# Sharing the final normalisation of the last two output tiles with the scalar and Pool engines, and a later place for the first state-read matmuls in each retention head

A Trainium2 kernel in raw Bass, reviewed for correctness before it was run.

## The reference

~~~python
import jax, jax.numpy as jnp
from jax import lax
import numpy as np
D_MODEL = 1024
BATCH = 1
SEQ = 512
DEPTH = 2
DEC_BATCH = 8
DEC_SEQ = 8
PAST_LEN = 4096
PAGE_SIZE = 128
N_META = 16
RET_HEADS = 4
RET_DK = 256
RET_DV = 512
RET_QK = RET_HEADS * RET_DK
RET_V = RET_HEADS * RET_DV
CHUNK = 128
ROPE_BASE = 10000.0
LRU_WIDTH = 1536
LRU_BLOCKS = 16
LRU_BLOCK = LRU_WIDTH // LRU_BLOCKS
CONV_W = 4
LRU_C = 8.0
EPS = 1e-6
SPLIT_IDX = (RET_QK,
             2 * RET_QK,
             2 * RET_QK + RET_V,
             2 * RET_QK + 2 * RET_V,
             2 * RET_QK + 2 * RET_V + LRU_WIDTH,
             2 * RET_QK + 2 * RET_V + 2 * LRU_WIDTH,
             2 * RET_QK + 2 * RET_V + 2 * LRU_WIDTH + D_MODEL)
IN_COLS = 2 * RET_QK + 2 * RET_V + 2 * LRU_WIDTH + 2 * D_MODEL
kernel_name = "hybrid_retention_rglru_meta_step"
def rmsnorm(x, g):
    xf = x.astype(jnp.float32)
    y = xf * lax.rsqrt(jnp.mean(xf * xf, axis=-1, keepdims=True) + EPS)
    return (y * g.astype(jnp.float32)).astype(x.dtype)
def rope(x, pos):
    half = x.shape[-1] // 2
    inv = ROPE_BASE ** (-jnp.arange(half, dtype=jnp.float32) / half)
    ang = pos.astype(jnp.float32)[:, None] * inv[None, :]
    cos = jnp.cos(ang)[None, :, None, :]
    sin = jnp.sin(ang)[None, :, None, :]
    xf = x.astype(jnp.float32)
    x1, x2 = xf[..., :half], xf[..., half:]
    return jnp.concatenate([x1 * cos - x2 * sin, x2 * cos + x1 * sin], axis=-1)
def retention_log_gamma():
    return jnp.log1p(-(2.0 ** (-5.0 - jnp.arange(RET_HEADS, dtype=jnp.float32))))
def retention_chunk(q, k, v, S, log_g):
    L = q.shape[1]
    idx = jnp.arange(L, dtype=jnp.float32)
    diff = idx[:, None] - idx[None, :]
    decay = jnp.where((diff >= 0)[None], jnp.exp(log_g[:, None, None] * jnp.maximum(diff, 0.0)[None]), 0.0)
    scores = jnp.einsum('blhd,bmhd->bhlm', q, k) * decay[None]
    inner = jnp.einsum('bhlm,bmhe->blhe', scores, v)
    cross_decay = jnp.exp(log_g[None, :] * (idx[:, None] + 1.0))
    cross = jnp.einsum('blhd,bhde->blhe', q, S) * cross_decay[None, :, :, None]
    state_decay = jnp.exp(log_g[None, :] * (L - 1.0 - idx)[:, None])
    S_new = jnp.exp(log_g * L)[None, :, None, None] * S + jnp.einsum(
        'blhd,blhe->bhde', k * state_decay[None, :, :, None], v)
    return inner + cross, S_new
def retention_prompt(q, k, v, log_g):
    B = q.shape[0]
    S0 = jnp.zeros((B, RET_HEADS, RET_DK, RET_DV), jnp.float32)
    o_meta, S = retention_chunk(q[:, :N_META], k[:, :N_META], v[:, :N_META], S0, log_g)
    def to_chunks(t):
        t = t[:, N_META:]
        n = t.shape[1] // CHUNK
        return t.reshape((B, n, CHUNK) + t.shape[2:]).swapaxes(0, 1)
    def body(S_c, qkv):
        qc, kc, vc = qkv
        o, S_n = retention_chunk(qc, kc, vc, S_c, log_g)
        return S_n, o
    S, o = lax.scan(body, S, (to_chunks(q), to_chunks(k), to_chunks(v)))
    o = o.swapaxes(0, 1).reshape(B, -1, RET_HEADS, RET_DV)
    return jnp.concatenate([o_meta, o], axis=1), S
def group_norm(o, g):
    mu = jnp.mean(o, axis=-1, keepdims=True)
    var = jnp.mean(jnp.square(o - mu), axis=-1, keepdims=True)
    y = (o - mu) * lax.rsqrt(var + EPS)
    B, L = o.shape[0], o.shape[1]
    return y.reshape(B, L, RET_V) * g.astype(jnp.float32)
def causal_conv(xb, buf, w, b):
    L = xb.shape[1]
    xp = jnp.concatenate([buf.astype(xb.dtype), xb], axis=1)
    y = b + sum(xp[:, j:j + L] * w[j] for j in range(CONV_W))
    return y, xp[:, -(CONV_W - 1):]
def rglru(xc, h0, w_r, b_r, w_i, b_i, lam):
    B, L, W = xc.shape
    xf = xc.astype(jnp.float32)
    xblk = xf.reshape(B, L, LRU_BLOCKS, LRU_BLOCK)
    r = jax.nn.sigmoid(jnp.einsum('blnc,ncd->blnd', xblk, w_r.astype(jnp.float32)).reshape(B, L, W) + b_r.astype(jnp.float32))
    i = jax.nn.sigmoid(jnp.einsum('blnc,ncd->blnd', xblk, w_i.astype(jnp.float32)).reshape(B, L, W) + b_i.astype(jnp.float32))
    log_a = -LRU_C * r * jax.nn.softplus(-lam.astype(jnp.float32))
    a = jnp.exp(log_a)
    bterm = jnp.sqrt(-jnp.expm1(2.0 * log_a)) * (i * xf)
    bterm = bterm.at[:, 0].add(a[:, 0] * h0.astype(jnp.float32))
    def comb(left, right):
        a1, b1 = left
        a2, b2 = right
        return a1 * a2, a2 * b1 + b2
    _, h = lax.associative_scan(comb, (a, bterm), axis=1)
    return h, h[:, -1]
def mixer_layer(x, pos, S0, conv_buf, h0, is_prompt, ln_g, w_in, cw, cb, w_r, b_r, w_i, b_i, lam, gn_g, w_a, w_b, w_o):
    B, L, _ = x.shape
    xn = rmsnorm(x, ln_g)
    proj = xn @ w_in
    q, k, v, z_a, x_b, z_b, g_a, g_b = jnp.split(proj, SPLIT_IDX, axis=-1)
    q = rope(q.reshape(B, L, RET_HEADS, RET_DK), pos)
    k = rope(k.reshape(B, L, RET_HEADS, RET_DK), pos) * (RET_DK ** -0.5)
    v = v.reshape(B, L, RET_HEADS, RET_DV).astype(jnp.float32)
    log_g = retention_log_gamma()
    if is_prompt:
        ret, S_new = retention_prompt(q, k, v, log_g)
    else:
        ret, S_new = retention_chunk(q, k, v, S0.astype(jnp.float32), log_g)
    o_a = group_norm(ret, gn_g).astype(x.dtype) * jax.nn.silu(z_a)
    xc, conv_new = causal_conv(x_b, conv_buf, cw, cb)
    h, h_last = rglru(xc, h0, w_r, b_r, w_i, b_i, lam)
    o_b = h.astype(x.dtype) * jax.nn.silu(z_b)
    merged = jax.nn.sigmoid(g_a) * (o_a @ w_a) + jax.nn.sigmoid(g_b) * (o_b @ w_b)
    return x + merged @ w_o, S_new, conv_new, h_last
def setup_inputs(seed: int = 0) -> dict:
    key = jax.random.key(seed)
    ks = jax.random.split(key, 24)
    f32 = jnp.float32
    a0 = jax.random.uniform(ks[12], (DEPTH, LRU_WIDTH), f32, 0.9, 0.999)
    return {
        "x_prompt": jax.random.normal(ks[0], (BATCH, SEQ, D_MODEL), f32),
        "x_sample": jax.random.normal(ks[1], (DEC_BATCH, DEC_SEQ, D_MODEL), f32),
        "state_ret": 0.3 * jax.random.normal(ks[2], (DEPTH, DEC_BATCH, RET_HEADS, RET_DK, RET_DV), f32),
        "state_conv": jax.random.normal(ks[3], (DEPTH, DEC_BATCH, CONV_W - 1, LRU_WIDTH), f32),
        "state_rglru": 0.5 * jax.random.normal(ks[4], (DEPTH, DEC_BATCH, LRU_WIDTH), f32),
        "meta_tokens": jax.random.normal(ks[5], (N_META, D_MODEL), f32),
        "ln_gain": 1.0 + 0.02 * jax.random.normal(ks[6], (DEPTH, D_MODEL), f32),
        "w_in": jax.random.normal(ks[7], (DEPTH, D_MODEL, IN_COLS), f32) * D_MODEL ** -0.5,
        "conv_w": jax.random.normal(ks[8], (DEPTH, CONV_W, LRU_WIDTH), f32) * CONV_W ** -0.5,
        "conv_b": 0.01 * jax.random.normal(ks[9], (DEPTH, LRU_WIDTH), f32),
        "w_r": jax.random.normal(ks[10], (DEPTH, LRU_BLOCKS, LRU_BLOCK, LRU_BLOCK), f32) * LRU_BLOCK ** -0.5,
        "b_r": 0.01 * jax.random.normal(ks[11], (DEPTH, LRU_WIDTH), f32),
        "w_i": jax.random.normal(ks[13], (DEPTH, LRU_BLOCKS, LRU_BLOCK, LRU_BLOCK), f32) * LRU_BLOCK ** -0.5,
        "b_i": 0.01 * jax.random.normal(ks[14], (DEPTH, LRU_WIDTH), f32),
        "lru_lambda": jnp.log(a0) - jnp.log1p(-a0),
        "gn_gain": 1.0 + 0.02 * jax.random.normal(ks[15], (DEPTH, RET_V), f32),
        "w_a": jax.random.normal(ks[16], (DEPTH, RET_V, D_MODEL), f32) * RET_V ** -0.5,
        "w_b": jax.random.normal(ks[17], (DEPTH, LRU_WIDTH, D_MODEL), f32) * LRU_WIDTH ** -0.5,
        "w_o": jax.random.normal(ks[18], (DEPTH, D_MODEL, D_MODEL), f32) * D_MODEL ** -0.5,
        "final_gain": 1.0 + 0.02 * jax.random.normal(ks[19], (D_MODEL,), f32),
    }
def reference(x_prompt, x_sample, state_ret, state_conv, state_rglru, meta_tokens, ln_gain, w_in, conv_w, conv_b,
              w_r, b_r, w_i, b_i, lru_lambda, gn_gain, w_a, w_b, w_o, final_gain):
    B = x_prompt.shape[0]
    meta = jnp.broadcast_to(meta_tokens.astype(x_prompt.dtype)[None], (B, N_META, D_MODEL))
    xp = jnp.concatenate([meta, x_prompt], axis=1)
    pos_p = jnp.arange(xp.shape[1], dtype=jnp.int32)
    xs = x_sample
    pos_s = PAST_LEN + jnp.arange(xs.shape[1], dtype=jnp.int32)
    ret_p, conv_p, h_p, ret_s, conv_s, h_s = [], [], [], [], [], []
    for l in range(DEPTH):
        params = (ln_gain[l], w_in[l], conv_w[l], conv_b[l], w_r[l], b_r[l], w_i[l], b_i[l], lru_lambda[l],
                  gn_gain[l], w_a[l], w_b[l], w_o[l])
        xp, S_pl, c_pl, h_pl = mixer_layer(
            xp, pos_p, None, jnp.zeros((B, CONV_W - 1, LRU_WIDTH), xp.dtype),
            jnp.zeros((B, LRU_WIDTH), jnp.float32), True, *params)
        xs, S_sl, c_sl, h_sl = mixer_layer(
            xs, pos_s, state_ret[l], state_conv[l], state_rglru[l], False, *params)
        ret_p.append(S_pl); conv_p.append(c_pl); h_p.append(h_pl)
        ret_s.append(S_sl); conv_s.append(c_sl); h_s.append(h_sl)
    y_prompt = rmsnorm(xp, final_gain)[:, N_META:]
    y_sample = rmsnorm(xs, final_gain)
    return (y_prompt, y_sample,
            jnp.stack(ret_p), jnp.stack(conv_p), jnp.stack(h_p),
            jnp.stack(ret_s), jnp.stack(conv_s), jnp.stack(h_s))
_drawn_inputs = setup_inputs
def setup_inputs(seed=0):
    import zlib
    import numpy as np
    out = dict(_drawn_inputs(seed))
    spreads = {}
    factors = {'b_r': 23.056, 'b_i': 8.0, 'gn_gain': 6.314, 'final_gain': 8.029}
    for name, (base, spread) in spreads.items():
        noise = np.random.default_rng([zlib.crc32(name.encode()), seed]).standard_normal(out[name].shape)
        drawn = base * np.exp(spread * noise) if base else spread * noise
        out[name] = __import__('jax').numpy.asarray(drawn.astype(out[name].dtype))
    for name, factor in factors.items():
        out[name] = (out[name] * factor).astype(out[name].dtype)
    return out
~~~

## The kernel before

This version passed the check below.

Parts that the change does not touch are left out, as marked.

~~~python
import concourse.bass as bass
from concourse import mybir
from contextlib import ExitStack
import numpy as np
D_MODEL, DEPTH, SEQ, N_META = 1024, 2, 512, 16
DEC_BATCH, DEC_SEQ, PAST_LEN = 8, 8, 4096
HEADS, DK, DV = 4, 256, 512
LRU, LRU_BLOCK, CONV_W, LRU_C = 1536, 96, 4, 8.0
EPS, ROPE_BASE = 1e-6, 10000.0
P = 128
TP = N_META + SEQ
TS = DEC_BATCH * DEC_SEQ
T = TP + TS
HALF = T // 2
HALVES = ((0, HALF), (HALF, T))
KT = D_MODEL // P
LT = LRU // P
GROUPS = 4
TB = 5
TAIL = T - 4 * P
TAILP = TP - 4 * P
BLK = [P, P, P, P, TAIL]
RING = 4
AHEAD = 3
S_RING = 4
PAIRS = ((0, 0), (0, 1), (1, 0), (1, 1), (1, 2), (2, 1), (2, 2))
GATE_ROWS = (((0, 0, 96),), ((0, 96, 128), (1, 0, 64)), ((1, 64, 128), (2, 0, 32)), ((2, 0, 128),))
GATE_RECTS = ((1, 0, 96, 128, 96, 128), (1, 2, 96, 128, 0, 64), (1, 1, 0, 64, 96, 128), (1, 3, 0, 64, 0, 64),
              (2, 3, 64, 128, 64, 128), (2, 5, 64, 128, 0, 32), (2, 4, 0, 32, 64, 128), (2, 6, 0, 32, 0, 32),
              (0, 0, 0, 128, 0, 128), (3, 6, 0, 128, 0, 128))
SCORE_JOBS = (((0, 0, 256, 0),), ((0, 256, 512, 0),), ((1, 0, 384, 0),), ((2, 0, 256, 0),),
              ((3, 0, 128, 0), (4, 0, TAIL, 128)))
KEY_BLOCKS = ((0, 1), (2, 3), (4,))
STACK = 4
QUAD = 32
PAIRED = 2
GROWS = 4
GREW = 2 * PAIRED + 2 * STACK
ORDER = (0, 2, 5, 7, 1, 3, 4, 6)
RAW = 4
VALUE_ORDER = (4, 0, 1, 2, 3)
def cut(l):
    first = N_META if l == DEPTH - 1 else 0
    return ((first, (first + T) // 2), ((first + T) // 2, T))
# ... lines 45 to 50 left out
PARTS = len(pieces(0))
SC_OFF = (0, 512, 896, 1152, 1280)
SC_W = 1280 + P
ROWS = 32
XPAD = TP + 3 + DEC_BATCH * (DEC_SEQ + 3)
C_COS, C_SIN = 0, T
C_D4 = 2 * T
C_KD = C_D4 + HEADS * TAIL
C_GQ = C_KD + HEADS * TB
C_G8 = C_GQ + HEADS * DEC_SEQ
C_QT = C_G8 + HEADS
C_ID = C_QT + HEADS * TAILP
C_W = C_ID + P
L_LN, L_GN = 0, KT
L_CW = L_GN + HEADS * 4
L_CB = L_CW + LT * CONV_W
L_BR = L_CB + LT
L_BI = L_BR + LT
L_LAM = L_BI + LT
L_CST = L_LAM + LT
L_H0 = L_CST + LT * DEC_BATCH * 3
L_W = L_H0 + LT * DEC_BATCH
SEQS = 1 + DEC_BATCH
def constants():
# ... lines 75 to 78 left out
    pos = np.concatenate([np.arange(TP), np.tile(PAST_LEN + np.arange(DEC_SEQ), DEC_BATCH)]).astype(np.float32)
# ... lines 80 to 163 left out
UNITS = DEPTH * UNITS_LAYER
def trunk(nc, x_in, w_units, gate_w, packs, final_gain, consts, decay, state_ret,
          y_out, ret_p, ret_s, conv_out, h_out):
    f32, f32r = mybir.dt.float32, mybir.dt.float32r
    ALU, ACT = mybir.AluOpType, mybir.ActivationFunctionType
    MUL, ADD, SUB = ALU.mult, ALU.add, ALU.subtract
    ds = bass.ds
    ctx = ExitStack()
    with ctx:
# ... lines 173 to 208 left out
        R = place([("qk", [P, 4, T], f32), ("qk_hi", [P, 4, T], f32r), ("vo", [P, TB * 512], f32),
# ... lines 210 to 256 left out
        trig = alias("trig", R["sc"][0], [P, 2, T])
        rstd = alias("rstd", R["sc_hi"][0] + (SC_W - T) * 4, [P, T])
        assert 2 * T <= SC_W
        xnf = alias("xnf", R["zz"][0] + 2 * T * 4, [P, 2, T])
        rot_k = alias("rot_k", R["kst"][0], [P, 2, T])
        assert R["kst"][0] + 2 * T * 4 <= R["kst3"][0]
        yT = alias("yT", Lr["xpad"][0], [P, KT, T])
        cos, sin = cst[:, C_COS:C_COS + T], cst[:, C_SIN:C_SIN + T]
        ident = cst[:, C_ID:C_ID + P]
        x_scr = nc.dram_tensor("x_scr", [DEPTH - 1, P, KT * T], f32, kind="Internal").ap()
        k_scr = nc.dram_tensor("k_scr", [TAIL // 8, STACK, 8, DK], f32, kind="Internal").ap()
        v_scr = nc.dram_tensor("v_scr", [TAIL // 8, STACK, 8, DV], f32, kind="Internal").ap()
        pair = [ctx.enter_context(nc.psum_tensor(f"bank{i}", [P, 2 * 512], f32)) for i in range(RING // 2)]
        pair += [ctx.enter_context(nc.psum_tensor(n, [P, 2 * 512], f32)) for n in ("sums", "last")]
# ... lines 271 to 277 left out
        def sem(name):
            return ctx.enter_context(nc.semaphore(name))
# ... lines 280 to 299 left out
        zt_ready, ktok_ready, vtok_ready, sc_ready = (sem(n) for n in (
            "zt_ready", "ktok_ready", "vtok_ready", "sc_ready"))
        oraw_ready, o_last_full, var_ready, rsd_ready, on_ready = (sem(n) for n in (
            "oraw_ready", "o_last_full", "var_ready", "rsd_ready", "on_ready"))
        s_in = [sem(f"s_in{i}") for i in range(S_RING)]
        s_out = [sem(f"s_out{i}") for i in range(S_RING)]
        s_upd, sp_ready, sp_out = sem("s_upd"), sem("sp_ready"), sem("sp_out")
        spx_hi, spx_lo, tail_full, tail_ready = sem("spx_hi"), sem("spx_lo"), sem("tail_full"), sem("tail_ready")
        grown_full, grown_free = sem("grown_full"), sem("grown_free")
        oa_ready, oah_ready, oal_ready, r_done, ret_stored = (sem(n) for n in (
            "oa_ready", "oah_ready", "oal_ready", "r_done", "ret_stored"))
        gwh_ready, gwl_ready, xch_ready, xcl_ready = (sem(n) for n in (
            "gwh_ready", "gwl_ready", "xch_ready", "xcl_ready"))
        gw_free, gw_in = sem("gw_free"), [sem("gw_in0"), sem("gw_in1")]
        xb_ready, xc_ready, zlt_ready, i_ready, at_ready, sqrt_ready, ob_ready = (sem(n) for n in (
            "xb_ready", "xc_ready", "zlt_ready", "i_ready", "at_ready", "sqrt_ready", "ob_ready"))
        gate_free, mix_in = sem("gate_free"), [sem("mix_in0"), sem("mix_in1")]
        lru_left = sem("lru_left")
        lru_out, obh_ready, obl_ready = sem("lru_out"), sem("obh_ready"), sem("obl_ready")
        ga_ready, ga_used, gb_ready = sem("ga_ready"), sem("ga_used"), sem("gb_ready")
        mg_ready, mgh_ready, mgl_ready = sem("mg_ready"), sem("mgh_ready"), sem("mgl_ready")
        y_ready, y_stored, passed = sem("y_ready"), sem("y_stored"), sem("passed")
        def wait_job(eng, ph, l, it, name):
            p = PH[ph]
            if p.ends[name]:
                eng.wait_ge(unit_done, l * UNITS_LAYER + it * p.units + (p.unit0 + p.nth[name]))
            else:
                eng.wait_ge(psum_full, l * FULL_LAYER + it * p.full + (p.full0 + p.nth[name]))
        def apart(eng):
            eng.sem_inc(passed, 1)
        def psum_of(ph, name):
            return bank[PH[ph].index[name] % RING]
        def freed(ph, name):
            return bank_free[PH[ph].index[name] % RING]
        def wait_bank(eng, ph, l, it, name):
            p = PH[ph]
            n = p.index[name]
            eng.wait_ge(bank_free[n % RING], l * (JOBS_LAYER // RING) + it * (p.count // RING)
                        + ((p.job0 + n) // RING + 1))
        GROUP = [2] + [4] * DEPTH
        NORM_AT = {1: (0, 1), 2: (2, 3), 3: (4, 5), 4: (6,), 5: (7,)}
        def buffer(n, k):
            return k // 2 % 2 if GROUP[n] == 2 else k % 2
# ... lines 343 to 352 left out
        def split_hi(act, ph, l, it, i):
# ... lines 354 to 357 left out
            act.wait_ge(unit_in[n % RING], arrived(l * UNITS_LAYER + it * p.units + p.unit0 + n))
            act.activation(w_hi[:, n % RING, :], w_raw[:, n % RING, :], ACT.Copy).then_inc(unit_hi, 1)
        def split_lo(dve, ph, l, it, i):
            p = PH[ph]
# ... lines 362 to 369 left out
        def _(sp):
            def load_x(k):
                sp.dma_start(acc[:, k:k + 2, :].rearrange("p k t -> p (k t)"), x_in[:, k * T:(k + 2) * T])\
                    .then_inc(x_init[k // 2], 16)
            def load_unit(i):
                sp.dma_start(w_raw[:, i, :], w_units[i]).then_inc(unit_in[i], 16)
            sp.dma_start(lp[:, 0:KT], packs[0][:, 0:KT]).then_inc(gain_in, 16)
            load_x(0)
            load_unit(0)
# ... lines 379 to 381 left out
            load_unit(1)
            sp.dma_start(cst[:, 0:C_D4], consts[:, 0:C_D4]).then_inc(trig_in, 16)
            load_unit(2)
            sp.dma_start(cst[:, C_D4:C_W], consts[:, C_D4:C_W]).then_inc(const_in, 16)
            load_unit(3)
            sp.dma_start(fgain[:, :], final_gain).then_inc(const_in, 16)
            sp.wait_ge(zero_ready, 1)
            sp.dma_start(k_scr[:, 3], kst3[0:TAIL, :].bitcast(f32)).then_inc(scr_in, 16)
            for n in range(2):
                sp.dma_start(v_scr[:, 3, :, n * DK:n * DK + DK], kst3[0:TAIL, :].bitcast(f32)).then_inc(scr_in, 16)
            def key_rows(hh):
                sp.wait_ge(ktok_ready, hh + 1)
                if hh:
                    sp.wait_ge(st_in, hh * 64)
                for n, src in enumerate((ktok_hi, ktok_lo, ktok_hi)):
                    sp.dma_start(k_scr[:, n], src[0:TAIL, 4, :].bitcast(f32)).then_inc(scr_in, 16)
            def key_stack(hh):
                sp.wait_ge(scr_in, 48 + hh * 96 + 48)
                sp.dma_start(kst[:, :, :].bitcast(f32), stacked(k_scr)).then_inc(st_in, 16)
                sp.dma_start(kst3[0:STACK * TAILP, :].bitcast(f32), k_scr[0:2].rearrange("s p r e -> (s p r) e"))\
                    .then_inc(st_in, 16)
            def value_stack(hh):
                sp.wait_ge(v_tail_ready, hh + 1)
                for n, src in enumerate((vtok_hi, vtok_hi, vtok_lo)):
                    sp.dma_start(v_scr[:, n], src[0:TAIL, 4, :].bitcast(f32)).then_inc(scr_in, 16)
                sp.wait_ge(scr_in, 48 + hh * 96 + 96)
                sp.dma_start(vst[:, :, :].bitcast(f32), stacked(v_scr)).then_inc(st_in, 16)
                sp.dma_start(vst3[0:STACK * TAILP, :].bitcast(f32), v_scr[0:2].rearrange("s p r e -> (s p r) e"))\
                    .then_inc(st_in, 16)
            def stacked(scr):
                return scr[2:10].rearrange("(g q) p r e -> (q p r) g e", g=2)
            for u in range(RING, UNITS):
                l, at = u // UNITS_LAYER, u % UNITS_LAYER
                sp.wait_ge(unit_done, u + 1 - RING)
                if is_value(u):
                    n = at % 16 - 4
                    for i in range(2):
                        k = 2 * n + i
                        sp.dma_start(w_raw[:, u % RING, i * DV:i * DV + DV].rearrange("p (c w) -> p c w", c=4),
                                     w_units[u - n:u - n + 4, :, k * P:k * P + P].rearrange("c p w -> p c w"))\
                            .then_inc(unit_in[u % RING], 16)
                else:
                    sp.dma_start(w_raw[:, u % RING, :], w_units[u]).then_inc(unit_in[u % RING], 16)
                if at < HEADS * 16:
                    hh = l * HEADS + at // 16
                    if at % 16 == 9:
                        key_rows(hh)
                    elif at % 16 == 10:
                        key_stack(hh)
                        value_stack(hh)
            for n, (a, b) in enumerate(cut(DEPTH - 1)):
                for k in range(0, KT, 2):
                    sp.wait_ge(y_ready, n * KT + k + 2)
                    sp.dma_start(y_out.rearrange("p (k t) -> p k t", k=KT)[:, k:k + 2, a:b], yT[:, k:k + 2, a:b])\
                        .then_inc(y_stored, 16)
            sp.wait_ge(y_stored, 16 * KT)
        @block.gpsimd
        def _(pool):
            pool.memset(ones[:, :], 1.0)
            pool.memset(eps[:, :], EPS)
            pool.memset(minus_half[:, 0:TB], -0.5)
            pool.drain().then_inc(ones_ready, 1)
            pool.dma_start(lp[:, KT:L_W], packs[0][:, KT:L_W]).then_inc(lp_in, 16)
            pool.dma_start(dec[:, :], decay[0]).then_inc(dec_in, 16)
            def power(tiles, rows, n):
                pool.wait_ge(var_ready, n)
                pool.tensor_tensor(rstd_gn[0:rows, tiles], mv[0:rows, tiles, 1], minus_half[0:rows, tiles],
                                   ALU.pow).then_inc(rsd_ready, 1)
            for l in range(0, DEPTH):
                if l >= 1:
                    pool.wait_ge(x_ready, l * KT)
                pool.memset(qz[:, :, :], 0.0).then_inc(qz_clear, 1)
                pool.memset(kst3[:, :].bitcast(f32), 0.0)
                pool.drain().then_inc(zero_ready, 1)
# ... lines 456 to 529 left out
                load_gates(1)
                mixes(0)
                load_gates(2)
                mixes(1)
                load_gates(3)
                mixes(2)
                mixes(3)
                pool.wait_ge(ob_ready, l * LT + LT)
                apart(pool)
                pool.dma_start(xT[:, :, :].rearrange("p k t -> p (k t)"), x_in if l == 0 else x_scr[l - 1])\
                    .then_inc(x_again, 16)
                pool.dma_start(lp[:, :], packs[ds(l + 1, 1)].rearrange("o p w -> (o p) w")).then_inc(lp_in, 16)
                pool.dma_start(conv_out[ds(l, 1)].rearrange("o p w -> (o p) w"),
                               conv_new[:, :, :, :].rearrange("p a b c -> p (a b c)")).then_inc(lru_out, 16)
                pool.dma_start(h_out[ds(l, 1)].rearrange("o p w -> (o p) w"),
                               h_new[:, :, :].rearrange("p a b -> p (a b)")).then_inc(lru_out, 16)
                pool.wait_ge(lru_out, l * 32 + 32)
                pool.sem_inc(lru_left, 1)
                if l + 1 < DEPTH:
                    pool.wait_ge(x_ready, l * KT + KT)
                    pool.dma_start(x_scr[l], acc[:, :, :].rearrange("p k t -> p (k t)")).then_inc(x_stored, 16)
            pool.wait_ge(lru_out, 32 * DEPTH)
            pool.wait_ge(lp_in, 16 * (DEPTH + 1))
            pool.wait_ge(dec_in, 16 * (DEPTH * HEADS + 1))
            pool.wait_ge(x_stored, 16 * (DEPTH - 1))
        @block.scalar
        def _(act):
            def root(n, which=(0, 1)):
                if 0 in which:
                    act.activation(tiny[:, 1, :], ones[:, 0:LT], ACT.Sqrt)
                for i in which:
                    a, b = cut_of_norm(n)[i]
                    act.wait_ge(sum_ready, 2 * n + i + 1)
                    act.activation(rstd[:, a:b], sums[i][:, 0:b - a], ACT.Sqrt, scale=1.0 / D_MODEL,
                                   bias=eps[:, 0:1]).then_inc(std_ready, 1)
            def square(n, k, of, cols=slice(0, T)):
                if k % GROUP[n]:
                    before = [j for j in range(k) if j % GROUP[n] and buffer(n, j) == buffer(n, k)]
                    if before:
                        act.wait_ge(sqs_ready, added(n, before[-1]))
                    act.activation(sq[:, buffer(n, k), cols], of, ACT.Square).then_inc(sq_ready, 1)
                else:
                    act.activation(sqs[:, k // GROUP[n], cols], of, ACT.Square).then_inc(sq_ready, 1)
            def gain_hi(l, k):
                act.activation(xg_hi[:, k, :], acc[:, k, :], ACT.Copy, scale=lp[:, L_LN + k:L_LN + k + 1])\
                   .then_inc(xgh_ready, 1)
            def first_hi(i):
                act.wait_ge(unit_in[i], 16)
                act.activation(w_hi[:, i, :], w_raw[:, i, :], ACT.Copy).then_inc(unit_hi, 1)
            act.wait_ge(ones_ready, 1)
            act.activation(tiny[:, 1, :], ones[:, 0:LT], ACT.Square)
            act.wait_ge(gain_in, 16)
            for k in range(0, KT, 2):
                act.wait_ge(x_init[k // 2], 16)
                if k < KT - 2:
                    gain_hi(0, k)
                    gain_hi(0, k + 1)
                    if k == 0:
                        first_hi(0)
                    square(0, k, acc[:, k, :])
                    square(0, k + 1, acc[:, k + 1, :])
                else:
                    square(0, k, acc[:, k, :])
                    square(0, k + 1, acc[:, k + 1, :])
                    gain_hi(0, k)
                    gain_hi(0, k + 1)
            first_hi(1)
            for l in range(0, DEPTH):
                first = cut(l)[0][0]
                root(l)
                def norm_hi(k):
                    act.wait_ge(xnf_ready, l * KT + (k + 1))
                    act.activation(xn_hi[:, k, :], xnf[:, k % 2, :], ACT.Copy).then_inc(xnh_ready, 1)
                if l == 0:
                    first_hi(2)
                for h in range(0, HEADS):
                    hh = l * HEADS + h
                    def tanh_z(i, which=(0, 1)):
                        for n in which:
                            a, b = cut(l)[n]
                            name = (("proj", i), n)
                            wait_job(act, "R", l, h, name)
                            act.activation(zz[:, i - 8, a:b], psum_of("R", name)[:, 0:b - a], ACT.Tanh, scale=0.5)\
                               .then_inc(zt_ready, 1)
                    for i in range(11):
                        if i == 4:
                            act.wait_ge(qk_ready, hh * 2 + 2)
                            act.activation(qk_hi[:, 2:4, :], qk[:, 2:4, :], ACT.Copy).then_inc(qkh_ready, 1)
                        if i >= 8:
                            tanh_z(i)
                        if i == 7:
                            act.wait_ge(v_tail_full, hh + 1)
                            act.activation(vtok_hi[0:TAIL, 4, :], v_last[0:TAIL, :], ACT.Copy).then_inc(vth_ready, 1)
                        if i != 7:
                            split_hi(act, "R", l, h, i)
# ... lines 625 to 654 left out
                    for c in range(2):
                        act.wait_ge(tail_full, hh + 1)
                        act.activation(Sp[:, c, :], sums[c][:, :], ACT.Copy).then_inc(tail_ready, 1)
                    for c in range(2):
                        wait_job(act, "R", l, h, ("state", c))
                        act.activation(S_hi[:, c, :], psum_of("R", ("state", c))[:, :], ACT.Copy).then_inc(spx_hi, 1)
                    act.wait_ge(o_last_full, hh + 1)
                    act.activation(o_tok[:, 4, :], o_last[:, :], ACT.Copy).then_inc(oraw_ready, 1)
                    for k, piece in enumerate(pieces(l)):
                        if k in (3, 5):
                            tanh_z(11, (k // 5,))
                        act.wait_ge(oa_ready, hh * PARTS + (k + 1))
                        what = (slice(None),) + piece
                        act.activation(oa_hi[what], oa[what], ACT.Copy).then_inc(oah_ready, 1)
                    for i in range(11, 16):
                        split_hi(act, "R", l, h, i)
# ... lines 671 to 674 left out
                act.wait_ge(lam_ready, l + 1)
                act.activation(tiny[:, 1, :], tiny[:, 0, :], ACT.Exp, scale=-1.0).then_inc(lamexp_ready, 1)
                def xb(it, g, t):
                    gg = l * GROUPS + it * 2 + g
# ... lines 679 to 684 left out
                    for n, (a, b) in enumerate(HALVES):
# ... lines 686 to 691 left out
                        else:
                            act.activation(xpad[:, t, 3 + HALF:3 + TP], ps[:, 0:TP - HALF], ACT.Copy)
                            act.activation(xpad[:, t, TP + 3:].rearrange("p (b x) -> p b x", b=DEC_BATCH)[:, :, 3:],
                                           ps[:, TP - HALF:HALF].rearrange("p (b x) -> p b x", b=DEC_BATCH),
                                           ACT.Copy).then_inc(freed("L", name), 1)
                    act.drain().then_inc(xb_ready, 1)
                    new = conv_new[:, ds(it * 6 + (g * 3 + t), 1), :, :]
# ... lines 699 to 702 left out
                def high_xc(gg, t):
                    act.wait_ge(xc_ready, gg * 3 + (t + 2))
                    apart(act)
                    act.activation(xc_hi[:, t, :], xc[:, t, :], ACT.Copy).then_inc(xch_ready, 1)
                def tanh_zl(it, g, t):
                    gg = l * GROUPS + it * 2 + g
# ... lines 709 to 751 left out
                for it in range(0, 2):
                    for g in range(2):
# ... lines 754 to 756 left out
                        act.wait_ge(gw_in[g], (l * 2 + it + 1) * 16 * len(GATE_RECTS))
                        act.activation(gw_hi[:, :, :], gw[:, g, :, :], ACT.Copy).then_inc(gwh_ready, 1)
                        high_xc(gg, 0)
                        xb(it, g, 2)
# ... lines 761 to 783 left out
                        for t in range(3):
                            act.activation(aa[:, t, :], rr[:, t, :], ACT.Exp, scale=lam_nc[:, ds(it * 6 + (g * 3 + t), 1)])
                            act.drain()
                            act.activation(rr[:, t, :], rr[:, t, :], ACT.Tanh, scale=lam_c[:, ds(it * 6 + (g * 3 + t), 1)])\
                               .then_inc(at_ready, 1)
                        if (it, g) != (1, 1):
# ... lines 790 to 795 left out
                for ph in ("GA", "GB"):
                    if ph == "GB":
                        act.wait_ge(ob_ready, l * LT + LT)
                        for k in range(LT):
                            act.activation(ob_hi[:, k, first:], ob[:, k, first:], ACT.Copy).then_inc(obh_ready, 1)
                    for it in range(0, 2):
                        for i in range(4):
# ... lines 803 to 806 left out
                for m in range(KT):
# ... lines 808 to 810 left out
                    act.wait_ge(mg_ready, l * KT + (m + 1))
                    act.activation(xn_hi[:, m, first:], acc[:, m, first:], ACT.Copy).then_inc(mgh_ready, 1)
                    if m % 2 == 0 or m == KT - 1:
                        split_hi(act, "B", l, 0, done)
                        done += 1
                for it in range(0, 2):
                    for i in range(4):
# ... lines 818 to 821 left out
                        if l + 1 < DEPTH:
                            act.wait_ge(lp_in, (l + 2) * 16)
                            if k < KT - 1:
                                gain_hi(l + 1, k)
                                square(l + 1, k, acc[:, k, :])
                            else:
                                square(l + 1, k, acc[:, k, :])
                                gain_hi(l + 1, k)
                        else:
                            square(l + 1, k, acc[:, k, first:], slice(first, T))
                        split_hi(act, "O", l, it, i)
            for n, (a, b) in enumerate(cut(DEPTH - 1)):
                for k in range(4, KT):
                    act.wait_ge(x_ready, (DEPTH - 1) * KT + 4 + n * 4 + (k - 3))
                    if k in (5, 6):
                        act.wait_ge(sqs_ready, added(DEPTH, 3))
                    if k == 7:
                        act.wait_ge(sqs_ready, added(DEPTH, 3) + 3 * n + 1)
                    dst = sqs[:, 1, a:b] if k == 4 else sq[:, k % 2, a:b]
                    act.activation(dst, acc[:, k, a:b], ACT.Square).then_inc(sq_ready, 1)
                    if (n, k) == (0, 4):
                        split_hi(act, "O", DEPTH - 1, 1, 0)
                root(DEPTH, (n,))
        @block.vector
        def _(dve):
            def rstd_root(n, i):
                a, b = cut_of_norm(n)[i]
                dve.wait_ge(std_ready, 2 * n + i + 1)
                dve.reciprocal(rstd[:, a:b], rstd[:, a:b])
            for i in range(RING):
                dve.sem_inc(bank_free[i], 1)
            dve.sem_inc(ret_stored, 1)
            dve.sem_inc(lru_left, 1)
            dve.sem_inc(xc_ready, 1)
            dve.sem_inc(grown_free, 1)
            def add_square(n, k, cols=slice(0, T), count=None):
                if k % GROUP[n]:
                    part = sqs[:, k // GROUP[n], cols]
                    dve.wait_ge(sq_ready, n * KT + k + 1 if count is None else count)
                    dve.tensor_tensor(part, part, sq[:, buffer(n, k), cols], ADD).then_inc(sqs_ready, 1)
            def gain_lo(l, k):
                dve.wait_ge(xgh_ready, l * KT + k + 1)
                dve.scalar_tensor_tensor(xg_lo[:, k, :], acc[:, k, :], lp[:, L_LN + k:L_LN + k + 1],
                                         xg_hi[:, k, :].bitcast(f32), MUL, SUB).then_inc(xg_ready, 1)
            def first_lo(i):
                dve.wait_ge(unit_hi, i + 1)
                dve.tensor_tensor(w_lo[:, i, :], w_raw[:, i, :], w_hi[:, i, :].bitcast(f32), SUB).then_inc(unit_lo, 1)
            dve.wait_ge(gain_in, 16)
            for k in range(0, KT, 2):
                dve.wait_ge(x_init[k // 2], 16)
# ... lines 872 to 880 left out
            for l in range(0, DEPTH):
                first, middle = cut(l)[0]
                dve.drain()
                dve.wait_ge(lp_in, l * 16 + 16)
# ... lines 885 to 888 left out
                dve.wait_ge(trig_in, 16)
                dve.tensor_tensor(trig[:, 0, :], cos, rstd[:, :], MUL)
                dve.tensor_tensor(trig[:, 1, :], sin, rstd[:, :], MUL)
                dve.drain()
                if l == 0:
                    first_lo(2)
                def norm(k):
                    if k < KT:
                        if k >= 2:
                            dve.drain()
                        dve.scalar_tensor_tensor(xnf[:, k % 2, :], acc[:, k, :], lp[:, L_LN + k:L_LN + k + 1],
                                                 rstd[:, :], MUL, MUL).then_inc(xnf_ready, 1)
                    if k >= 1:
                        dve.wait_ge(xnh_ready, l * KT + k)
# ... lines 903 to 1295 left out
                def low_merged(m):
                    dve.wait_ge(mgh_ready, l * KT + (m + 1))
                    dve.tensor_tensor(xn_lo[:, m, first:], acc[:, m, first:], xn_hi[:, m, first:].bitcast(f32), SUB)\
                       .then_inc(mgl_ready, 1)
                for m in range(KT):
                    for n, (a, b) in enumerate(cut(l)):
                        if n == 1 and m >= 1:
                            split_lo(dve, "B", l, 0, done)
# ... lines 1304 to 1309 left out
                    dve.drain()
                    dve.tensor_tensor(acc[:, m, first:], acc[:, m, first:], sg[:, m, first:], ADD).then_inc(mg_ready, 1)
                    if m >= 1:
                        low_merged(m - 1)
# ... lines 1314 to 1319 left out
                def new_x(it, i, n):
                    a, b = cut(l)[n]
                    k, name = it * 4 + i, (("proj", i), n)
                    wait_job(dve, "O", l, it, name)
                    return dve.scalar_tensor_tensor(acc[:, k, a:b], psum_of("O", name)[:, 0:b - a], 0.5,
                                                    xT[:, k, a:b], MUL, ADD)
                for it in range(0, 2):
# ... lines 1327 to 1344 left out
            def result(n, k):
                a, b = cut(DEPTH - 1)[n]
                dve.scalar_tensor_tensor(yT[:, k, a:b], acc[:, k, a:b], fgain[:, k:k + 1], rstd[:, a:b], MUL, MUL)\
                   .then_inc(y_ready, 1)
            def last_tile(n, k):
                new_x(1, k - 4, n).then_inc(freed("O", (("proj", k - 4), n)), 1)
                dve.drain().then_inc(x_ready, 1)
            def last_square(n, k):
                a, b = cut(DEPTH - 1)[n]
                add_square(DEPTH, k, slice(a, b), DEPTH * KT + 4 + n * 4 + (k - 3))
            for n in range(2):
                for k in range(4, KT):
                    last_tile(n, k)
                    last_square(n, k)
                    if (n, k) == (0, 4):
                        split_lo(dve, "O", DEPTH - 1, 1, 0)
                    if n == 1 and k == 4:
                        rstd_root(DEPTH, 0)
                        dve.drain()
                    if n == 1 and k in (5, 6):
                        for j in range(4):
                            result(0, (k - 5) * 4 + j)
            rstd_root(DEPTH, 1)
            dve.drain()
            for k in range(KT):
                result(1, k)
        @block.tensor
        def _(pe):
            def three(ps, slot, at, x_hi, x_lo, first, last):
                cols = slice(at * P, at * P + P)
                pe.matmul(ps, w_hi[:, slot, cols], x_hi, start=first, stop=False)
                pe.matmul(ps, w_lo[:, slot, cols], x_hi, start=False, stop=False)
                return pe.matmul(ps, w_hi[:, slot, cols], x_lo, start=False, stop=last)
            def done(ph, name, ins):
                ends = PH[ph].ends[name]
                ins.then_inc(unit_done if ends else psum_full, ends or 1)
            def wait_unit(ph, l, it, i):
                p = PH[ph]
                pe.wait_ge(unit_lo, l * UNITS_LAYER + it * p.units + (p.unit0 + i + 1))
            def project(ph, l, it, tile, i, which=(0, 1), left=None):
                x_hi, x_lo = left or (xn_hi, xn_lo)
                every = ph == "R" and 2 <= tile[1] < 4 or ph == "L" and tile[2] < 3
                wait_unit(ph, l, it, i)
                for n in which:
                    a, b = (HALVES if every else cut(l))[n]
                    name = (tile, n)
                    wait_bank(pe, ph, l, it, name)
# ... lines 1392 to 1395 left out
            def project_first(ph, l, it, ready, first=0, left=None, sums_at=None, behind=3):
                x_hi, x_lo = left or (xn_hi, xn_lo)
                columns = cut(l)
                for step in range(KT + behind):
                    if step == sums_at:
# ... lines 1401 to 1433 left out
            for l in range(0, DEPTH):
                for h in range(0, HEADS):
                    hh = l * HEADS + h
                    def cross(part):
                        for c in range(2):
                            for n in range(part * S_RING, part * S_RING + S_RING):
# ... lines 1440 to 1488 left out
                            elif u == 3:
                                ins.then_inc(v_tail_full, 1)
                        if u < 3:
                            done("R", ("apart", u), ins)
                    raw = (xg_hi, xg_lo)
                    if h == 0:
                        project_first("R", l, h, xg_ready, 0, raw, *((6, KT) if l == 0 else (5, 3)))
                    else:
                        project("R", l, h, ("proj", 0), 0)
                        project("R", l, h, ("proj", 1), 1)
                    for i in (2, 3):
                        project("R", l, h, ("proj", i), i, (0, 1), raw if h == 0 else None)
                    values(0)
                    if hh == 0:
                        pe.wait_ge(const_in, 32)
                    pe.wait_ge(qk_ready, hh * 2 + 2)
                    keys(0)
                    keys(1)
                    values(1)
                    pe.wait_ge(kt_free, hh * 3 + 1)
                    keys(2)
                    cross(0)
                    values(2)
                    values(3)
                    project("R", l, h, ("proj", 8), 8)
                    pe.wait_ge(st_in, hh * 64 + 64)
                    pe.wait_ge(kt_free, hh * 3 + 3)
                    grow(0)
                    project("R", l, h, ("proj", 9), 9, (0,))
                    grow(1)
                    project("R", l, h, ("proj", 9), 9, (1,))
                    pe.wait_ge(qkl_ready, hh + 1)
                    for n, parts in enumerate(SCORE_JOBS):
                        name = ("score", n)
                        wait_bank(pe, "R", l, h, name)
                        for j, a, b, to in parts:
                            rows = BLK[j]
                            for c in range(2):
                                left, queries = slice(j * P, j * P + rows), slice(j * P + a, j * P + b)
                                ins = three_of(psum_of("R", name)[0:rows, to:to + b - a],
                                               qk_hi[:, 2 + c, left], qk_lo[:, 2 + c, left],
                                               qk_hi[:, c, queries], qk_lo[:, c, queries], c == 0, c == 1)
                        done("R", name, ins)
                    project("R", l, h, ("proj", 10), 10)
                    pe.wait_ge(vtok_ready, hh + 1)
                    pe.wait_ge(sc_ready, hh + 1)
                    for i in range(4):
                        name = ("inner", i)
                        wait_bank(pe, "R", l, h, name)
# ... lines 1538 to 1560 left out
                    prompt_state(1)
                    cross(1)
                    for c in range(2):
                        pe.wait_ge(spx_lo, hh * 2 + c + 1)
# ... lines 1565 to 1710 left out
def kernel(**inputs):
# ... lines 1712 to 1740 left out
    for name, v in ins.items():
        v = np.ascontiguousarray(v)
        arrays[f"in_{name}"] = v
        args.append(nc.dram_tensor(f"in_{name}", v.shape, mybir.dt.from_np(v.dtype), kind="ExternalInput").ap())
    for name, shape in outs.items():
        args.append(nc.dram_tensor(f"out_{name}", shape, mybir.dt.float32, kind="ExternalOutput").ap())
# ... lines 1747 to 1756 left out
~~~

## The change

The end of the kernel is a chain on the vector engine: the reciprocal of the root, then eight scaled tiles of the second column half. The change takes tiles 6 and 7 of that half off the vector engine. The scalar engine multiplies them by `fgain` while the norm is still being summed, Pool multiplies them by `rstd` once the reciprocal is out, and the store waits for Pool. In each retention head the tensor engine now issues `cross(0)` after the value work and projection 8, so that it does not stall early on the decode states arriving from DRAM.

~~~diff
--- before.py
+++ after.py
@@ -317,8 +317,9 @@
         lru_left = sem("lru_left")
         lru_out, obh_ready, obl_ready = sem("lru_out"), sem("obh_ready"), sem("obl_ready")
         ga_ready, ga_used, gb_ready = sem("ga_ready"), sem("ga_used"), sem("gb_ready")
         mg_ready, mgh_ready, mgl_ready = sem("mg_ready"), sem("mgh_ready"), sem("mgl_ready")
+        last_rstd, last_scaled, last_ready = sem("last_rstd"), sem("last_scaled"), sem("last_ready")
         y_ready, y_stored, passed = sem("y_ready"), sem("y_stored"), sem("passed")
         def wait_job(eng, ph, l, it, name):
             p = PH[ph]
             if p.ends[name]:
@@ -430,9 +431,12 @@
                         key_stack(hh)
                         value_stack(hh)
             for n, (a, b) in enumerate(cut(DEPTH - 1)):
                 for k in range(0, KT, 2):
-                    sp.wait_ge(y_ready, n * KT + k + 2)
+                    if (n, k) == (1, KT - 2):
+                        sp.wait_ge(last_ready, 2)
+                    else:
+                        sp.wait_ge(y_ready, n * KT + k + 2)
                     sp.dma_start(y_out.rearrange("p (k t) -> p k t", k=KT)[:, k:k + 2, a:b], yT[:, k:k + 2, a:b])\
                         .then_inc(y_stored, 16)
             sp.wait_ge(y_stored, 16 * KT)
         @block.gpsimd
@@ -547,8 +551,13 @@
                 pool.sem_inc(lru_left, 1)
                 if l + 1 < DEPTH:
                     pool.wait_ge(x_ready, l * KT + KT)
                     pool.dma_start(x_scr[l], acc[:, :, :].rearrange("p k t -> p (k t)")).then_inc(x_stored, 16)
+            a, b = cut(DEPTH - 1)[1]
+            pool.wait_ge(last_rstd, 1)
+            for k in (KT - 2, KT - 1):
+                pool.wait_ge(last_scaled, k - KT + 3)
+                pool.tensor_tensor(yT[:, k, a:b], yT[:, k, a:b], rstd[:, a:b], MUL).then_inc(last_ready, 1)
             pool.wait_ge(lru_out, 32 * DEPTH)
             pool.wait_ge(lp_in, 16 * (DEPTH + 1))
             pool.wait_ge(dec_in, 16 * (DEPTH * HEADS + 1))
             pool.wait_ge(x_stored, 16 * (DEPTH - 1))
@@ -840,15 +849,21 @@
                     dst = sqs[:, 1, a:b] if k == 4 else sq[:, k % 2, a:b]
                     act.activation(dst, acc[:, k, a:b], ACT.Square).then_inc(sq_ready, 1)
                     if (n, k) == (0, 4):
                         split_hi(act, "O", DEPTH - 1, 1, 0)
+                if n == 1:
+                    for k in (KT - 2, KT - 1):
+                        act.activation(yT[:, k, a:b], acc[:, k, a:b], ACT.Copy, scale=fgain[:, k:k + 1])\
+                           .then_inc(last_scaled, 1)
                 root(DEPTH, (n,))
         @block.vector
         def _(dve):
             def rstd_root(n, i):
                 a, b = cut_of_norm(n)[i]
                 dve.wait_ge(std_ready, 2 * n + i + 1)
-                dve.reciprocal(rstd[:, a:b], rstd[:, a:b])
+                ins = dve.reciprocal(rstd[:, a:b], rstd[:, a:b])
+                if (n, i) == (DEPTH, 1):
+                    ins.then_inc(last_rstd, 1)
             for i in range(RING):
                 dve.sem_inc(bank_free[i], 1)
             dve.sem_inc(ret_stored, 1)
             dve.sem_inc(lru_left, 1)
@@ -1365,9 +1380,9 @@
                         for j in range(4):
                             result(0, (k - 5) * 4 + j)
             rstd_root(DEPTH, 1)
             dve.drain()
-            for k in range(KT):
+            for k in range(KT - 2):
                 result(1, k)
         @block.tensor
         def _(pe):
             def three(ps, slot, at, x_hi, x_lo, first, last):
@@ -1506,14 +1521,14 @@
                     keys(1)
                     values(1)
                     pe.wait_ge(kt_free, hh * 3 + 1)
                     keys(2)
-                    cross(0)
                     values(2)
                     values(3)
                     project("R", l, h, ("proj", 8), 8)
                     pe.wait_ge(st_in, hh * 64 + 64)
                     pe.wait_ge(kt_free, hh * 3 + 3)
+                    cross(0)
                     grow(0)
                     project("R", l, h, ("proj", 9), 9, (0,))
                     grow(1)
                     project("R", l, h, ("proj", 9), 9, (1,))
~~~

## The check

The check is the build for the chip, then a run in the instruction-level simulator with its race detector on. The run must end, and the outputs must be finite and agree with the reference within bounds. The ways it can end:

A. it passes
B. a data race: two accesses to the same memory (SBUF, PSUM or DRAM) that nothing orders, a PSUM bank conflict among them
C. a semaphore race: a wait that different increments can meet, or an increment or clear that is not ordered with a wait and can change what the wait sees
D. deadlock or hang: instructions wait on each other for ever, whether the build finds the cycle, the simulator stops, or the run times out
E. NaN or inf turns up in an output or on the way
F. wrong values: finite, but they differ from the reference by more than the check allows
G. a read of memory that was never written or still holds another tile's data, or an access out of bounds
H. the build refuses the kernel: no space, an operand or instruction that the hardware rules do not allow, or a check of the builder such as low-precision accumulation
I. the chip stops the program with an error

## The review, before the run

**Output tail, `yT[:, 6:8, 304:592]`.** For the last layer `cut` gives (16, 304) and (304, 592).
- Writers and reader are chained. ACT's Copy does `.then_inc(last_scaled, 1)`, and Pool waits `last_scaled >= k - KT + 3`, which is 1 then 2. Pool's multiply increments `last_ready`, and SP waits `last_ready >= 2` before the one DMA that covers both tiles.
- DVE no longer writes this piece, because its loop is `range(KT - 2)`. `result(0, j)` writes only columns 16 to 304, so it is disjoint.

**ACT's inputs.**
- `acc[:, 6:8, a:b]` comes from `last_tile(1, 6)` and `last_tile(1, 7)`. The preceding loop at n=1, k=7 waited `x_ready >= 8 + 4 + 4 + 4 = 20`. The last layer gives 4 + 8 = 12 on top of 8, so this covers every `new_x`.
- `fgain` is loaded under `const_in`. PE waits `const_in >= 32` in the first head, and ACT is far downstream of PE.
- A `[P,1]` scale on `ACT.Copy` is already used in `gain_hi`.

**Old tenants of `yT`.** It is an alias over the recurrence buffers.
- At the moment of its copies ACT has DVE's clock up to `last_tile(1, 7)`, and through it all of PE's output projection.
- What ACT lacks, compared with DVE at the old `result(1, 6)`, is its own last Square, the last `add_square`, the final sum matmuls, and the root and reciprocal of that half. Those work on `acc`, `sq`, `sqs`, `ones`, `eps`, `sums` and `rstd`, which were already live while `result(0, j)` filled other parts of `yT`. No new overlap appears.

**`rstd`.** ACT's root writes it and DVE's reciprocal overwrites it. `last_rstd` is attached to that reciprocal only for `(DEPTH, 1)`, so it fires once. Pool waits for 1 before reading, and nothing writes `rstd` afterwards.

**Counts.**
- `y_ready` now ends at 8 + 6 = 14. The highest remaining wait is at (1, 4): 8 + 4 + 2 = 14.
- `y_stored` still gets 8 DMAs × 16 = 128 = `16 * KT`.
- Each new semaphore has one incrementing engine. Three more leave the total below the 256 on the core, of which some are reserved, by a rough count.

**Liveness of the tail.** ACT's copies precede `root(DEPTH, (1,))` and wait on nothing new. Pool reaches the new code after its layer loop, which never depended on `y`. SP reaches the last store after `y_ready` 14. No cycle.

**Legality and numerics.** Pool touches SBUF only, all operands start at partition 0, and it already runs `tensor_tensor`. The in-place multiply is elementwise, so each core stays in its own partitions, as the Trainium skill's GPSIMD page describes. The product order (acc·gain)·rstd is unchanged.

**`cross(0)`, the place of least trust,** since its body is left out.
- Its own waits were satisfiable at an earlier PE position, so they are at a later one. A deadlock needs some engine to wait for `cross(0)` before it serves `values(2)`, `values(3)`, projection 8, `st_in` or `kt_free`. The visible ACT and SP streams wait there on `v_tail_full`, `v_tail_ready`, `ktok_ready`, `unit_done` and `scr_in`. None of these comes from the state product.
- State slots: the decode state can be updated only after its growth product. `cross(0)` is still issued before `grow(0)`, so PE order still puts the read before any `grown_full`, and before a reload into the ring of four.
- PSUM: `cross(0)` appears to open the accumulation in `o_last`, closed much later. In the old order that group stayed open across `values(3)`, whose tail goes to `v_last`, and across projection 8, which uses the ring. Projection 8's ring banks must already be separate from `o_last` in this kernel, or its first matmul would have cleared the group's bits (the Trainium skill's PSUM page); `v_last` is likely a separate bank too. Starting the group later only shortens its life.
- Ring order: `bank_free` waits follow fixed job indices. If `cross(0)` were a ring job, the move would break them. Its two halves, with `o_last_full` far later, point to the bank outside the ring.
- Waits lost for the skipped-over work: `values(2)`, `values(3)` and projection 8 use units and normalised x, each with its own `wait_unit`, and projection 8 also with its own `wait_bank`. The old `v_last` was released by the `grown_free` wait in `values(0)`.

Chances: A 0.86, B 0.04, C 0.01, D 0.05, E 0.005, F 0.02, G 0.005, H 0.01, I 0.00.
Forecast: A.

## The result

The version failed with a data race.

~~~text
RaceCondition: Single-core race (core 0)
WRITE(kst3_78) without proper synchronization with prior op WRITE(kst3_78) which is Pool instruction #188, but this WRITE is only synchronized with Pool instructions through #187. The current op is SDMA packets on HWDGE queue of SP (qSPDynamicHW) engines 0,1,2,3,4,5,6,7,8,9,10,11,12,13,14,15 (#210 on engine 0).
Prior Instruction I-1184 :  PL Memset out=[dt.float32@kst3_78_set:[[256, 128], [1, 256]]] mode=Const constant=0 
Current Instruction I-497 :  SP DMACopy out=[dt.float32@kst3_78_set:[[256, 64], [1, 256]]] in=[dt.float32@k_scr_set:[[256, 64], [1, 256]]] queue=qSPDynamicHW mode=Copy oob_is_err=True cce_op=AluOpType.bypass single_packet=False ant_dge_precooked=False  update:S[st_in]+=16
~~~

## The repair

A later version passed the same check. Against the failing version:

~~~diff
--- before.py
+++ after.py
@@ -391,18 +391,20 @@
             for n in range(2):
                 sp.dma_start(v_scr[:, 3, :, n * DK:n * DK + DK], kst3[0:TAIL, :].bitcast(f32)).then_inc(scr_in, 16)
             def key_rows(hh):
                 sp.wait_ge(ktok_ready, hh + 1)
                 if hh:
                     sp.wait_ge(st_in, hh * 64)
                 for n, src in enumerate((ktok_hi, ktok_lo, ktok_hi)):
                     sp.dma_start(k_scr[:, n], src[0:TAIL, 4, :].bitcast(f32)).then_inc(scr_in, 16)
             def key_stack(hh):
+                if hh % HEADS == 0:
+                    sp.wait_ge(zero_ready, hh // HEADS + 1)
                 sp.wait_ge(scr_in, 48 + hh * 96 + 48)
                 sp.dma_start(kst[:, :, :].bitcast(f32), stacked(k_scr)).then_inc(st_in, 16)
                 sp.dma_start(kst3[0:STACK * TAILP, :].bitcast(f32), k_scr[0:2].rearrange("s p r e -> (s p r) e"))\
                     .then_inc(st_in, 16)
             def value_stack(hh):
                 sp.wait_ge(v_tail_ready, hh + 1)
                 for n, src in enumerate((vtok_hi, vtok_hi, vtok_lo)):
                     sp.dma_start(v_scr[:, n], src[0:TAIL, 4, :].bitcast(f32)).then_inc(scr_in, 16)
                 sp.wait_ge(scr_in, 48 + hh * 96 + 96)
~~~

## Why

**The fault.** Pool clears `kst3` once per layer:

- `pool.memset(qz[:, :, :], 0.0).then_inc(qz_clear, 1)`
- `pool.memset(kst3[:, :].bitcast(f32), 0.0)`
- `pool.drain().then_inc(zero_ready, 1)`

The `kst3` memset has no semaphore of its own, so the first signal that announces it is the drain's `zero_ready`. `zero_ready` therefore reaches 1 in layer 0 and 2 in layer 1. SP's visible stream waits for it once, with `sp.wait_ge(zero_ready, 1)` before its unit loop. Yet `key_stack(hh)` writes `kst3[0:STACK * TAILP, :]` in every head. With TAILP = 528 - 512 = 16 that is 64 rows, the `[256, 64]` of the message.

In layer 0 SP's own wait covers the write, so the failing write belongs to layer 1. Its first head is hh = 4. There SP had no wait for the second clear, and the order held only through a chain of other waits.

**How the change cut the chain.** SP calls `key_stack` at `at % 16 == 10`, after `sp.wait_ge(unit_done, u + 1 - RING)`. For hh = 4, u is UNITS_LAYER + 10, so the wait is for UNITS_LAYER + 7. Units 0 to 3 of a head are projections, and units 4 to 7 are `values(0)` to `values(3)`. If each unit ends once, in that order, the seventh end is `values(2)`, through its `done("R", ("apart", u), ins)`.

In the old order PE issued `keys(2)`, `cross(0)`, `values(2)`. The `unit_done` that SP saw therefore carried everything `cross(0)` had waited for. In the new order `cross(0)` comes after `values(2)`, `values(3)` and projection 8, so that signal no longer carries it. `value_stack`'s wait on `v_tail_ready` cannot help, because SP reaches it only after `key_stack`'s DMAs.

The message fits this. SP is synchronized through Pool #187 and the memset is #188. In source order the instruction just before that memset is the `qz` memset, which does signal, through `qz_clear`. The drain after the memset is not covered.

**The repair.** `key_stack` now waits `zero_ready >= hh // HEADS + 1` when `hh % HEADS == 0`. For hh = 4 that is 2, the count given by layer 1's drain. This puts the DMA after the memset itself, so it cures the missing order and does not merely silence the check. For hh = 0 the value is 1, which SP has already waited for. Heads 5 to 7 follow in SP's program order.

The repair leaves `cross(0)` in its new place and leaves the whole output tail alone. The tail code (`last_rstd`, `last_scaled`, `last_ready`) runs after the last head and has no part in this fault.

**Not settled.** The body of `cross(0)` and Pool's lines 456 to 529 are left out. Which wait in `cross(0)` brought Pool's later work is therefore not shown; a decode-state load issued by Pool after the drain is one candidate. That the move cut the chain rests on the old version passing and on the tail coming too late to matter. Moving `cross(0)` back with no new wait was not run.

## On a chip

It could do harm: the engines are independent and nothing orders the two writes, so a late memset could put zeros over the stacked key rows and spoil the results that use them, with no error raised. It would probably be rare, since the `kst3` memset directly follows the `qz` memset, which was ordered, and SP first waits for its `k_scr` writes to complete, at about 2 µs of fixed cost per DMA by the Trainium skill's DMA page. This rests on the code and the skill pages; no chip run is shown.

## The review in hindsight

The review rightly put least trust in `cross(0)`, but asked too narrow a question about it. "Its own waits were satisfiable at an earlier PE position, so they are at a later one" settles liveness only. "None of these comes from the state product" again treats SP's waits as things that might block, not as things that bring order.

Under "Waits lost for the skipped-over work" it checked only what `values(2)`, `values(3)` and projection 8 themselves need. It did not ask whether another engine relied on the waits of `cross(0)` through the `unit_done` those steps signal.

The visible code gave the warning. `zero_ready` is incremented once per layer, SP waits only for 1, and `key_stack` writes `kst3` in both layers. Counting increments against waits for that older semaphore, not only for the three new ones, would have shown the second clear with no direct wait in SP's stream. Following SP's wait for UNITS_LAYER + 7 to `values(2)`, which the move put ahead of `cross(0)`, would then have shown that the change could cut an indirect order, though the body of `cross(0)` is not printed.

The checks of the output tail stand: the repaired version keeps that code unchanged and passed.

## What to carry to other kernels

When an instruction with waits moves later in its stream, list every signal sent between the old place and the new one: each may no longer carry those waits to the engines that listen to it. Look in those engines for writes and reads that had no direct wait and were ordered only through the chain. A buffer that is cleared again on each trip needs an order for every clear, such as a wait whose value grows with the trip; a single wait for 1 by itself covers only the first clear.
